# Final RMSNorm handled per token tile, and the overflow branch turned into an If/Else on ScalarE and VectorE

A Trainium2 kernel in raw Bass, reviewed for correctness before it was run.

## The reference

~~~python
import jax, jax.numpy as jnp
from jax import lax
import numpy as np
D_MODEL = 1024
BATCH = 1
SEQ = 256
DEPTH = 2
CHUNK = 64
Q_BLOCK = 128
CONV_WIDTH = 1024
CONV_GROUPS = 16
CONV_K = 3
MLA_HEADS = 16
QK_NOPE = 64
QK_ROPE = 32
V_DIM = 64
Q_LORA = 256
KV_LORA = 128
ROPE_THETA = 10000.0
N_BRANCH = 2
D_FF_DENSE = 2816
N_EXPERTS = 8
TOP_K = 2
D_FF_EXPERT = 1792
N_DENSE = (DEPTH + 1) // 2
N_MOE = DEPTH // 2
EPS = 1e-6
IN_SIZES = (CONV_WIDTH, CONV_WIDTH, CONV_WIDTH, Q_LORA, KV_LORA + QK_ROPE, N_BRANCH * D_MODEL)
IN_COLS = sum(IN_SIZES)
kernel_name = "hybrid_shortconv_mla_moe_trunk"
def rmsnorm(x, g):
    xf = x.astype(jnp.float32)
    inv = lax.rsqrt(jnp.mean(xf * xf, axis=-1, keepdims=True) + EPS)
    return (xf * inv).astype(x.dtype) * g
def rope_tables(positions):
    inv_freq = ROPE_THETA ** (-jnp.arange(0, QK_ROPE, 2, dtype=jnp.float32) / QK_ROPE)
    ang = positions.astype(jnp.float32)[..., None] * inv_freq
    return jnp.cos(ang), jnp.sin(ang)
def apply_rope(t, cos, sin):
    t1, t2 = jnp.split(t, 2, axis=-1)
    cos = cos.astype(t.dtype)
    sin = sin.astype(t.dtype)
    return jnp.concatenate([t1 * cos - t2 * sin, t1 * sin + t2 * cos], axis=-1)
def short_conv_mixer(gate_b, gate_c, u, conv_w, w_out):
    z = gate_c * u
    z = lax.conv_general_dilated(
        z, conv_w.astype(z.dtype), window_strides=(1,), padding=[(CONV_K - 1, 0)],
        dimension_numbers=("NWC", "WIO", "NWC"), feature_group_count=CONV_WIDTH)
    return (gate_b * z) @ w_out
def chunk_causal_attention(q_nope, q_rope, k_nope, k_rope, v):
    B, S, H, _ = q_nope.shape
    n_blk = S // Q_BLOCK
    scale = (QK_NOPE + QK_ROPE) ** -0.5
    k_chunk = jnp.arange(S) // CHUNK
    def to_blocks(t):
        return jnp.moveaxis(t.reshape((B, n_blk, Q_BLOCK) + t.shape[2:]), 1, 0)
    def one_block(args):
        blk, qn, qr = args
        s = (jnp.einsum("bqhd,bkhd->bhqk", qn, k_nope).astype(jnp.float32)
             + jnp.einsum("bqhr,bkr->bhqk", qr, k_rope).astype(jnp.float32)) * scale
        q_chunk = (blk * Q_BLOCK + jnp.arange(Q_BLOCK)) // CHUNK
        mask = k_chunk[None, :] <= q_chunk[:, None]
        s = jnp.where(mask[None, None], s, -jnp.inf)
        p = jax.nn.softmax(s, axis=-1).astype(v.dtype)
        return jnp.einsum("bhqk,bkhd->bqhd", p, v)
    o = lax.map(one_block, (jnp.arange(n_blk), to_blocks(q_nope), to_blocks(q_rope)))
    return jnp.moveaxis(o, 0, 1).reshape(B, S, H, V_DIM)
def mla_mixer(c_q, c_kv_full, cos, sin, g_q, g_kv, w_uq, w_ukv, w_o):
    B, S, _ = c_q.shape
    c_q = rmsnorm(c_q, g_q)
    q = (c_q @ w_uq).reshape(B, S, MLA_HEADS, QK_NOPE + QK_ROPE)
    q_nope = q[..., :QK_NOPE]
    q_rope = apply_rope(q[..., QK_NOPE:], cos[:, :, None, :], sin[:, :, None, :])
    c_kv = rmsnorm(c_kv_full[..., :KV_LORA], g_kv)
    k_rope = apply_rope(c_kv_full[..., KV_LORA:], cos, sin)
    kv = (c_kv @ w_ukv).reshape(B, S, MLA_HEADS, QK_NOPE + V_DIM)
    k_nope = kv[..., :QK_NOPE]
    v = kv[..., QK_NOPE:]
    o = chunk_causal_attention(q_nope, q_rope, k_nope, k_rope, v)
    return o.reshape(B, S, MLA_HEADS * V_DIM) @ w_o
def swiglu(t, w_gate, w_up, w_down):
    return (jax.nn.silu(t @ w_gate) * (t @ w_up)) @ w_down
def moe_swiglu(x, w_router, w_gate, w_up, w_down):
    B, S, D = x.shape
    t = x.reshape(B * S, D)
    logits = (t @ w_router).astype(jnp.float32)
    top_vals, top_idx = lax.top_k(logits, TOP_K)
    top_w = jax.nn.softmax(top_vals, axis=-1)
    gates = jnp.sum(jax.nn.one_hot(top_idx, N_EXPERTS, dtype=jnp.float32) * top_w[..., None], axis=1)
    out = jnp.zeros_like(t)
    for e in range(N_EXPERTS):
        out = out + gates[:, e:e + 1].astype(t.dtype) * swiglu(t, w_gate[e], w_up[e], w_down[e])
    return out.reshape(B, S, D)
def setup_inputs(seed: int = 0) -> dict:
    key = jax.random.key(seed)
    ks = jax.random.split(key, 32)
    def nrm(k, shape, fan_in):
        return jax.random.normal(k, shape, jnp.float32) * (fan_in ** -0.5)
    def gain(k, shape):
        return 1.0 + 0.05 * jax.random.normal(k, shape, jnp.float32)
    x = jax.random.normal(ks[0], (BATCH, SEQ, D_MODEL), jnp.float32)
    offset = jax.random.randint(ks[1], (BATCH,), 0, 64, dtype=jnp.int32) * CHUNK
    positions = offset[:, None] + jnp.arange(SEQ, dtype=jnp.int32)[None, :]
    H = MLA_HEADS
    return {
        "x": x,
        "positions": positions,
        "norm_mix": gain(ks[2], (DEPTH, D_MODEL)),
        "w_in": nrm(ks[3], (DEPTH, D_MODEL, IN_COLS), D_MODEL),
        "b_gate": 0.02 * jax.random.normal(ks[4], (DEPTH, N_BRANCH * D_MODEL), jnp.float32),
        "conv_w": nrm(ks[5], (DEPTH, CONV_K, 1, CONV_WIDTH), CONV_K),
        "w_conv_out": nrm(ks[6], (DEPTH, CONV_WIDTH, D_MODEL), CONV_WIDTH),
        "norm_q": gain(ks[7], (DEPTH, Q_LORA)),
        "norm_kv": gain(ks[8], (DEPTH, KV_LORA)),
        "w_uq": nrm(ks[9], (DEPTH, Q_LORA, H * (QK_NOPE + QK_ROPE)), Q_LORA),
        "w_ukv": nrm(ks[10], (DEPTH, KV_LORA, H * (QK_NOPE + V_DIM)), KV_LORA),
        "w_attn_out": nrm(ks[11], (DEPTH, H * V_DIM, D_MODEL), H * V_DIM),
        "w_mix_out": nrm(ks[12], (DEPTH, D_MODEL, D_MODEL), D_MODEL),
        "norm_ffn": gain(ks[13], (DEPTH, D_MODEL)),
        "dense_w_gate": nrm(ks[14], (N_DENSE, D_MODEL, D_FF_DENSE), D_MODEL),
        "dense_w_up": nrm(ks[15], (N_DENSE, D_MODEL, D_FF_DENSE), D_MODEL),
        "dense_w_down": nrm(ks[16], (N_DENSE, D_FF_DENSE, D_MODEL), D_FF_DENSE),
        "router_w": nrm(ks[17], (N_MOE, D_MODEL, N_EXPERTS), D_MODEL),
        "moe_w_gate": nrm(ks[18], (N_MOE, N_EXPERTS, D_MODEL, D_FF_EXPERT), D_MODEL),
        "moe_w_up": nrm(ks[19], (N_MOE, N_EXPERTS, D_MODEL, D_FF_EXPERT), D_MODEL),
        "moe_w_down": nrm(ks[20], (N_MOE, N_EXPERTS, D_FF_EXPERT, D_MODEL), D_FF_EXPERT),
        "norm_final": gain(ks[21], (D_MODEL,)),
    }
def reference(x, positions, norm_mix, w_in, b_gate, conv_w, w_conv_out, norm_q, norm_kv,
              w_uq, w_ukv, w_attn_out, w_mix_out, norm_ffn, dense_w_gate, dense_w_up,
              dense_w_down, router_w, moe_w_gate, moe_w_up, moe_w_down, norm_final):
    cos, sin = rope_tables(positions)
    split_at = [int(v) for v in np.cumsum(IN_SIZES)[:-1]]
    h = x
    for layer in range(DEPTH):
        xn = rmsnorm(h, norm_mix[layer])
        proj = xn @ w_in[layer]
        gate_b, gate_c, u, c_q, c_kv_full, gate_logits = jnp.split(proj, split_at, axis=-1)
        y_a = short_conv_mixer(gate_b, gate_c, u, conv_w[layer], w_conv_out[layer])
        y_b = mla_mixer(c_q, c_kv_full, cos, sin, norm_q[layer], norm_kv[layer],
                        w_uq[layer], w_ukv[layer], w_attn_out[layer])
        g_a, g_b = jnp.split(jax.nn.sigmoid(gate_logits + b_gate[layer]), N_BRANCH, axis=-1)
        h = h + (g_a * y_a + g_b * y_b) @ w_mix_out[layer]
        xn = rmsnorm(h, norm_ffn[layer])
        i = layer // 2
        if layer % 2 == 0:
            f = swiglu(xn, dense_w_gate[i], dense_w_up[i], dense_w_down[i])
        else:
            f = moe_swiglu(xn, router_w[i], moe_w_gate[i], moe_w_up[i], moe_w_down[i])
        h = h + f
    return rmsnorm(h, norm_final)
_drawn_inputs = setup_inputs
def setup_inputs(seed=0):
    import zlib
    import numpy as np
    out = dict(_drawn_inputs(seed))
    spreads = {}
    factors = {'norm_q': 2.828, 'norm_kv': 3.466}
    for name, (base, spread) in spreads.items():
        noise = np.random.default_rng([zlib.crc32(name.encode()), seed]).standard_normal(out[name].shape)
        drawn = base * np.exp(spread * noise) if base else spread * noise
        out[name] = __import__('jax').numpy.asarray(drawn.astype(out[name].dtype))
    for name, factor in factors.items():
        out[name] = (out[name] * factor).astype(out[name].dtype)
    return out
~~~

## The kernel before

This version passed the check below.

Parts that the change does not touch are left out, as marked.

~~~python
from contextlib import ExitStack
import concourse.bass as bass
import numpy as np
from concourse import mybir
F32 = mybir.dt.float32
F32R = mybir.dt.float32r
I32 = mybir.dt.int32
U32 = mybir.dt.uint32
ACT = mybir.ActivationFunctionType
ALU = mybir.AluOpType
AX = mybir.AxisListType.X
ds = bass.ds
P = 128
D = 1024
KC = D // P
S = 256
NT = S // P
DEPTH = 2
CHUNK = 64
CONV_K = 3
HEADS, NOPE, ROPE, VD = 16, 64, 32, 64
QK = NOPE + ROPE
RH = ROPE // 2
Q_LORA, KV_LORA = 256, 128
LAT = Q_LORA + KV_LORA + ROPE
LC = (Q_LORA + KV_LORA) // P
F_DENSE, F_EXPERT, EXPERTS = 2816, 1792, 8
EPS = 1e-6
THETA = 10000.0
SCALE = float(QK) ** -0.5
MASKED = -1e30
NB = 512
HB = 256
HC = HB // P
SLOT = 2048
G_CHUNKS = ((0, 3), (3, 3), (6, 2))
COL_B, COL_C, COL_U, COL_LAT, COL_G = 0, D, 2 * D, 3 * D, 3 * D + LAT
BLK_LAT, BLK_CU, BLK_B, BLK_GATE0, BLK_UQ, BLK_UKV, BLK_CONV, BLK_GATE, BLK_CONV1, BLK_ATT, BLK_MIX, MIXER = (
    0, 1, 5, 7, 8, 9, 10, 11, 14, 15, 17, 19)
DENSE = F_DENSE // HB
MIX = (0, MIXER + DENSE)
FFN = (MIXER, 2 * MIXER + DENSE)
SLAB_SIZES = tuple(n * NB for _, n in G_CHUNKS)
LAT_SIZES = tuple(n * LAT for _, n in G_CHUNKS)
UQ_SIZES = (2 * NB,) * 3
UKV_SIZES = (2 * NB, NB, NB)
FFN_SIZES = (SLOT,) * 3
# ... lines 48 to 60 left out
GRANULE_AHEAD = {6 * g + s: (BLK_GATE + g + 1, j) for g in range(2) for s, j in ((2, 0), (4, 1), (6, 2))}
# ... lines 62 to 64 left out
GATE_BLK = (BLK_GATE0, BLK_GATE, BLK_GATE + 1, BLK_GATE + 2)
GATE_PAIR = (PAIR_GATE0, PAIR_GATE, PAIR_GATE + 1, PAIR_GATE + 2)
GATE_SLOTS = 6
HALF = F_EXPERT // 2
HN, HK = HALF // 2, HALF // P
FIRST_KEY = 4096.0
GU_N = 2 * KC
STEPS = 2 * EXPERTS
ROUNDS = 2
RAW_SLOTS, W_SLOTS, SLOT_W = 12, 8, 1024
GRANULES = [(r, k, n) for r in range(ROUNDS) for k in range(STEPS + 1) for n in range(GU_N + HK)
            if (k < STEPS if n < GU_N else k > 0)]
SEQ = {g: i for i, g in enumerate(GRANULES)}
PER_ROUND = len(GRANULES) // ROUNDS
def granule_width(n):
    return HALF if n < GU_N else D
PAIRS_E = EXPERTS // 2
SMALL = P // 2
# ... lines 83 to 86 left out
SPLITS = []
for i in range(0, len(GRANULES), 2):
    SPLITS += [(i, 2)] if granule_width(GRANULES[i][2]) == granule_width(GRANULES[i + 1][2]) else [(i, 1), (i + 1, 1)]
SPLIT_OF = {i + x: m for m, (i, n) in enumerate(SPLITS) for x in range(n)}
def slot_history(slots):
    return [i - slots if i >= slots else None for i in range(len(GRANULES))]
H_SLOTS = (2, 3, 4, 5)
def h_slots_read(r, slots):
    return SPLIT_OF[max(i for i in range(PER_ROUND * r, PER_ROUND * (r + 1)) if (i + RAW_SLOTS // 2) % RAW_SLOTS in slots)] + 1
RAW_BEFORE, W_BEFORE = slot_history(RAW_SLOTS), slot_history(W_SLOTS)
BETWEEN = {(STEPS - 1, 20): ("hidden", STEPS - 1, 0)}
# ... lines 98 to 110 left out
BETWEEN_ORDER = [BETWEEN[at] for at in sorted(BETWEEN)]
TURN = {what: i for i, what in enumerate(BETWEEN_ORDER)}
def build_trunk(nc, x, positions, norm_mix, w_in, b_gate, conv_w, w_conv_out, norm_q, norm_kv, w_uq, w_ukv,
# ... lines 114 to 116 left out
    with ctx:
# ... lines 118 to 131 left out
        def sem(name):
            return ctx.enter_context(nc.semaphore(name))
# ... lines 134 to 148 left out
        COL_LAT_GAIN, COL_NORM = DEPTH * CONV_K * KC, DEPTH * (CONV_K * KC + LC)
        NCOL = COL_NORM + 2 * DEPTH * KC
# ... lines 151 to 210 left out
        bank = [ctx.enter_context(nc.psum_tensor(f"bank{i}", [P, NB], F32)) for i in range(8)]
        B_QK, B_S, B_PT, B_O = 4, 5, 6, 7
        B_T = 4
        T_FIRST, T_MIXER1 = (0, 1, 2, 3, 6, 7, 0, 1), (6, 7, 6, 7)
        B_LAT, B_LT = 4, 6
# ... lines 216 to 242 left out
        e_raw_in = [sem(f"e_raw_in{s}") for s in range(RAW_SLOTS)]
        e_hi_made, e_lo_made, e_used, e_silu_made, e_hid_made, e_hid_tr, e_hT_hi_made, e_hT_lo_made = (sem(n) for n in (
            "e_hi_made", "e_lo_made", "e_used", "e_silu_made", "e_hid_made", "e_hid_tr", "e_hT_hi_made", "e_hT_lo_made"))
        logits_made, lmax_made, lexp_made, rw_scaled, hT_act, hT_dve, ones_made, angle_made, sines_made = (sem(n) for n in (
            "logits_made", "lmax_made", "lexp_made", "rw_scaled", "hT_act", "hT_dve", "ones_made", "angle_made", "sines_made"))
        weighed, squared, var_made, weighted, scaled_act, scaled_dve, h_hi_made, h_lo_made, first_columns, order_made, gates_made, gate_tr, gate_in, e_fold_made, e_folded = (sem(n) for n in (
            "weighed", "squared", "var_made", "weighted", "scaled_act", "scaled_dve", "h_hi_made", "h_lo_made", "first_columns", "order_made", "gates_made", "gate_tr", "gate_in", "e_fold_made", "e_folded"))
        down_made, dve_link, pool_link, stored = (sem(n) for n in ("down_made", "dve_link", "pool_link", "stored"))
        B_GU, B_HT = 4, 6
        B_X, B_Y, B_GATE, B_UP = (2, 3), (0, 1), (4, 5), (6, 7)
        B_XHI, B_XLO = (4, 5, 6, 7), (2, 3, 0, 1)
        B_BACK = (4, 5, 6, 7)
        BACK_ORDER = (0, 2, 1, 3)
        OUTS = 1 + PAIRS
        def by_dve(pair, t):
            return pair == PAIR_GATE0 or pair >= PAIR_GATE or (t == 0 and PAIR_UKV <= pair < PAIR_CONV)
        def wait_read(eng, L, pair, t):
            mine = [by_dve(p, t) == by_dve(pair, t) for p in range(PAIRS)]
            eng.wait_ge((dve_out if by_dve(pair, t) else act_out)[t], sum(mine) * L + sum(mine[:pair + 1]))
        def wait_residual(eng, N):
            if N == 0:
                for u in range(2):
                    eng.wait_ge(h_in[u], 16)
            elif N % 2:
                for t in range(NT):
                    wait_read(eng, N // 2, PAIRS - 1, t)
            else:
                eng.wait_ge(h_new, (4, 4 + 4 * PAIRS_E)[N // 2 - 1])
        def tap_col(L, n, c):
            at_col = (L * CONV_K + n) * KC + c
# ... lines 273 to 276 left out
        FIRST = [(c, j, c - c0) for j, (c0, n) in enumerate(G_CHUNKS) for c in range(c0, c0 + n)]
        LAST_OF = {c0 + n - 1: j for j, (c0, n) in enumerate(G_CHUNKS)}
        def norm_gain_col(N, c):
# ... lines 280 to 282 left out
            return cols[:, at_col:at_col + 1]
        def wait_out(eng, L, pair, t):
            if pair == PAIR_UKV and t == 1:
                pair, t = pair + 1, 0
            if t == 0:
                eng.wait_ge(out_made, OUTS * L + 1 + pair + 1)
            else:
                b, j = ((BLK_CU + pair, 2) if pair < PAIR_UQ else (BLK_UQ, pair - PAIR_UQ) if pair < PAIR_UKV else
                        (BLK_UKV, pair - PAIR_UKV - 1) if pair < PAIR_CONV else (BLK_CONV + pair - PAIR_CONV, 2))
                eng.wait_ge(used[j], MIX[L] + b + 1)
        def wait_pair_free(eng, L, pair, t):
            if pair >= 2:
                wait_read(eng, L, pair - 2, t)
        def raw_of(i, n=1):
            at_slot = (i + RAW_SLOTS // 2) % RAW_SLOTS
# ... lines 298 to 313 left out
        def small_both(p):
            return slice(P + 2 * P * (p % 2), 2 * P + 2 * P * (p % 2))
        def wait_x_read(eng, r, what):
            kind, n, q = what
            if kind == "hidden":
                eng.wait_ge(e_hT_lo_made, 2 * (STEPS * r + n) + q + 1)
            elif kind == "tokens_hi":
                eng.wait_ge(x_hi_in, 4 * (EXPERTS // 2 * r + n) + q + 1)
            elif kind == "tokens_lo":
                eng.wait_ge(x_lo_in, 4 * (EXPERTS // 2 * r + n) + q + 1)
            elif kind == "sel":
                eng.wait_ge(selT_in, EXPERTS // 2 * r + n + 1)
            elif kind == "gate":
                eng.wait_ge(gate_in, PAIRS_E * r + n + 1)
            else:
                eng.wait_ge(h_new, 4 + 4 * (PAIRS_E * r + n) + q + 1)
        def second_round(eng, round_of, after=None):
            eng.wait_ge(flag_made, 1)
            over = eng.value_load(flag[0:1, 0:1], min_val=0, max_val=1)
            with eng.If(over > 0):
                round_of(1)
                if after is not None:
                    after()
        block = ctx.enter_context(nc.Block())
        @block.sync
        def _(sp):
            loaded_reg = sp.alloc_register("loaded")
            def load(b, j, first, parts, settled=False):
                at_span_start = isinstance(b, int) and b == first
                before = {FFN[0]: MIX[0], MIX[1]: FFN[0], FFN[1]: MIX[1]}.get(first) if at_span_start else first
                loaded = raw_value(b - 1, j, before) if settled or b >= 1 else None
                if not isinstance(b, int):
                    sp.reg_mov(loaded_reg, loaded)
                    loaded = sp.snap(loaded_reg)
                if settled or b >= 2:
# ... lines 349 to 378 left out
            for L in range(DEPTH):
                B = MIX[L]
# ... lines 381 to 408 left out
                else:
                    def expert_loads(r):
                        experts_at = {}
                        if r:
                            sp.wait_ge(back_made, 4 * PAIRS_E)
                        for i in range(PER_ROUND * r, PER_ROUND * (r + 1)):
                            _, k, n = GRANULES[i]
# ... lines 416 to 425 left out
                                sp.wait_ge(lo_made[s % 6 // 2], MIX[1] + (BLK_MIX, BLK_MIX + 1)[s < RAW_SLOTS // 2] + 1)
                            else:
                                sp.wait_ge(e_lo_made, SPLIT_OF[RAW_BEFORE[i]] + 1)
                            if n < GU_N:
                                w, c, col = (moe_w_gate, moe_w_up)[n // KC][0], n % KC, k % 2 * HALF
                                src = w[ds(experts_at[k // 2], 1), c * P:(c + 1) * P, col:col + HALF]
                            else:
                                row = ((k - 1) % 2 * HK + n - GU_N) * P
                                src = moe_w_down[0][ds(experts_at[(k - 1) // 2], 1), row:row + P, :]
                            sp.dma_start(raw_of(i)[:, 0, :], src.rearrange("o p n -> (o p) n")).then_inc(e_raw_in[i % RAW_SLOTS], 16)
                    expert_loads(0)
                    second_round(sp, expert_loads)
            for u in range(2):
                part = slice(u * NB, (u + 1) * NB)
                for t, scaled in enumerate((scaled_act, scaled_dve)):
                    sp.wait_ge(scaled, u + 1)
                    sp.dma_start(out[0, t * P:(t + 1) * P, part], weighted_sum[:, t, part]).then_inc(stored, 16)
            sp.wait_ge(stored, 16 * 4)
        @block.gpsimd
        def _(pool):
            links = [0]
            def link(ins):
                links[0] += 1
                ins.then_inc(pool_link, 1)
                pool.wait_ge(pool_link, links[0])
            for t in range(NT):
                pool.dma_start(pos_i[:, t:t + 1], positions[0, t * P:(t + 1) * P].rearrange("(p o) -> p o", o=1)).then_inc(pos_in, 16)
# ... lines 453 to 465 left out
            def norm_root(N):
                pool.wait_ge(sq_act, N + 1)
                pool.wait_ge(sq_dve, N + 1)
                link(pool.tensor_scalar(var, sq_sum, 1.0 / D, EPS, ALU.mult, ALU.add))
                pool.tensor_tensor(rstd[N], var, minus_half[:, 0:2], ALU.pow).then_inc(rstd_made, 1)
            norm_root(0)
            pool.dma_start(rwt[:, :].rearrange("p (c e) -> p c e", e=EXPERTS),
                           router_w[0].rearrange("(c p) e -> p c e", p=P)).then_inc(router_in, 16)
            for L in range(DEPTH):
# ... lines 475 to 479 left out
                link(pool.tensor_tensor(lat_rstd, lat_var, minus_half, ALU.pow))
                pool.wait_ge(rstd_made, 2 * L + 1)
                for n in range(2):
                    pool.tensor_tensor(lat_rstd[:, 2 * n:2 * n + 2], lat_rstd[:, 2 * n:2 * n + 2], rstd[2 * L],
# ... lines 484 to 489 left out
                if L == 1:
                    pool.dma_start(gain[:, :], norm_ffn[1].partition_broadcast(P)).then_inc(gain_in, 16)
                    pool.iota(iota_i[:, :], pattern=[[1, S]], base=1, channel_multiplier=0).then_inc(iota_made, 1)
                    link(pool.memset(ones[:, :], 1.0))
                    pool.affine_select(out=tri[:, :], in_=ones[:, :], compare_op=ALU.is_ge, fill=0.0, base=0,
                                       pattern=[[1, P]], channel_multiplier=-1).then_inc(iota_made, 1)
                norm_root(2 * L + 1)
                if L == 0:
                    pool.wait_ge(m_made, 4)
                    for t in range(NT):
                        pool.dma_start(gates[:, t, :], b_gate[1].partition_broadcast(P)).then_inc(bias_in, 16)
            pool.wait_ge(weighed, 2 * NT)
            pool.wait_ge(gain_in, 16)
            pool.dma_start(gain[:, :], norm_final.partition_broadcast(P)).then_inc(gain_in, 16)
            pool.wait_ge(var_made, 1)
            pool.tensor_tensor(rstd[4], var, minus_half[:, 0:2], ALU.pow).then_inc(rstd_made, 1)
        @block.scalar
        def _(act):
            def hi(b, j, n, first, settled=False):
                act.wait_ge(raw_in[j], raw_value(b, j, first))
                if settled or b >= 1:
                    reader, value = free_after(b, j) if isinstance(b, int) else (j, b)
                    act.wait_ge(used[reader], value)
                act.activation(w_hi[:, weight_slot(b, j), 0:n], raw[:, b % 2, j, 0:n], ACT.Copy).then_inc(hi_made[j], 1)
            def his(L, b):
                first = MIX[L] if b < MIXER else FFN[L]
                for j in range(3 if b < MIXER else 2):
                    hi(MIX[L] + b, j, mixer_sizes(b)[j], first)
            def square_tile(N):
                wait_residual(act, N)
                act.activation(xs[:, 0, :], h[:, 0, :], ACT.Square, accum_out=sq_sum[:, 0:1]).then_inc(sq_act, 1)
            def transposed_hi(use, dst, banks=range(4)):
                for n in banks:
# ... lines 523 to 532 left out
            def out_copy(L, pair, dst):
                for t in range(NT):
                    wait_out(act, L, pair, t)
                    act.activation(dst(t), bank[2 * (pair % 2) + t][:, :], ACT.Copy,
                                   scale=rstd[2 * L][:, t:t + 1] if pair < PAIR_UQ else 1.0).then_inc(act_out[t], 1)
            def mixer(L):
                B = MIX[L]
                if L == 0:
                    act.wait_ge(gain0_made, 1)
                    for n in range(4):
                        for c, j, at_c in FIRST[2 * n:2 * n + 2]:
                            act.wait_ge(tr_made if c % 2 else first_tr, n + 1)
                            act.activation(aT_hi[:, c, :], bank[T_FIRST[c]][:, 0:S], ACT.Copy,
                                           scale=norm_gain_col(0, c)).then_inc(tr_hi if c % 2 else first_aT_hi, 1)
                            act.wait_ge(raw_in[LAST_OF[c]] if c in LAST_OF else first_in[c], 16)
                            act.activation(w_hi[:, j, at_c * LAT:(at_c + 1) * LAT], raw[:, 0, j, at_c * LAT:(at_c + 1) * LAT],
# ... lines 549 to 553 left out
                else:
# ... lines 555 to 558 left out
                    his(L, BLK_CU)
                act.wait_ge(rstd_made, 2 * L + 1)
                for t in range(NT):
                    act.wait_ge((out_made, used[2])[t], (OUTS * L + 1, MIX[L] + BLK_LAT + 1)[t])
                    for n, (a, b) in enumerate(((0, Q_LORA), (Q_LORA, Q_LORA + KV_LORA))):
                        act.activation(mixed[:, t, a:b], bank[B_LAT + t][:, a:b], ACT.Square, scale=rstd[2 * L][:, t:t + 1],
                                       accum_out=lat_sq[:, 2 * n + t:2 * n + t + 1]).then_inc(lat_squared, 1)
                for t in range(NT):
                    act.activation(mixed[:, t, LAT - ROPE:LAT], bank[B_LAT + t][:, LAT - ROPE:LAT], ACT.Copy,
                                   scale=rstd[2 * L][:, t:t + 1]).then_inc(lat_scaled, 1)
                if L == 0:
                    hi(B + BLK_CU + 1, 0, SLAB_SIZES[0], B)
                act.wait_ge(lat_rstd_made, 2 * (L + 1))
                for t in range(NT):
                    for n, (a, b) in enumerate(((0, Q_LORA), (Q_LORA, Q_LORA + KV_LORA))):
                        act.activation(mixed[:, t, a:b], bank[B_LAT + t][:, a:b], ACT.Copy,
                                       scale=lat_rstd[:, 2 * n + t:2 * n + t + 1]).then_inc(lat_scaled, 1)
                if L == 0:
                    act.wait_ge(angle_made, 1)
                    act.activation(ang[:, 2:4, :, :], ang[:, 0:2, :, :], ACT.Sin).then_inc(sines_made, 1)
                for p in range(6):
# ... lines 580 to 588 left out
                    if p == 1:
                        for c in range(LC):
                            act.wait_ge(lat_tr, 2 * L + (1 if c < 2 else 2))
                            act.activation(lT_hi[:, c, :], bank[B_LT + c // 2][:, c % 2 * S:(c % 2 + 1) * S], ACT.Copy,
                                           scale=latent_gain_col(L, c)).then_inc(lat_hi, 1)
                    if p == 4:
                        for n in range(4):
# ... lines 596 to 689 left out
            def silu(F, fb):
                for t in range(NT):
                    act.wait_ge((gu_made, used[1])[t], (fb + 1, F + 1)[t])
                    act.activation(sg[:, t, :], bank[B_GU + t][:, 0:HB], ACT.Silu,
                                   scale=rstd[1][:, t:t + 1]).then_inc(silu_made, 1)
            def hidden_hi(fb, dst=hT_hi):
                act.wait_ge(hid_tr, fb + 1)
# ... lines 697 to 714 left out
            F = FFN[0]
            hi(F + 1, 0, SLOT, F, True)
            act.wait_ge(rstd_made, 2)
            silu(F, 0)
            hi(F + 1, 1, SLOT, F, True)
# ... lines 720 to 727 left out
            mixer(1)
            act.wait_ge(rstd_made, 4)
            for t in range(NT):
                act.wait_ge(weighed, 2 + t + 1)
                act.activation(xn_hi[:, t, :], hg[:, t, :], ACT.Copy, scale=rstd[3][:, t:t + 1]).then_inc(xn_hi_made, 1)
            act.wait_ge(lmax_made, 1)
            for t in range(NT):
                act.activation(rt[:, t, 5, 0:1], rt[:, t, 4, 0:1], ACT.Exp, scale=rstd[3][:, t:t + 1]).then_inc(lexp_made, 1)
            expert_hi(6)
            def tokens_of(b):
                return bank[b][:, 0:3 * P].rearrange("p (c s) -> p c s", c=2)
            def pair_hi(r, p, q, b):
                act.wait_ge(x_hi_tr, 4 * (PAIRS_E * r + p) + q + 1)
                dst = xT[:, 2 * q:2 * q + 2, :]
                act.activation(dst[:, :, small_hi(p)], tokens_of(b)[:, :, P:P + SMALL], ACT.Copy)
                act.activation(dst[:, :, 0:P], tokens_of(b)[:, :, 0:P], ACT.Copy).then_inc(x_hi_in, 1)
            def pair_lo(r, p, q, b):
                act.wait_ge(x_lo_tr, 4 * (PAIRS_E * r + p) + q + 1)
                dst = xT[:, 2 * q:2 * q + 2, :]
                act.activation(dst[:, :, small_lo(p)], tokens_of(b)[:, :, P:P + SMALL], ACT.Copy)
                act.activation(dst[:, :, 2 * P:3 * P], tokens_of(b)[:, :, 0:P], ACT.Copy).then_inc(x_lo_in, 1)
            def sel_transposed(r, p, b):
                act.wait_ge(selT_tr, PAIRS_E * r + p + 1)
                act.activation(selT[:, p % 2, :, :], bank[b][:, :].rearrange("p (x s) -> p x s", s=S), ACT.Copy).then_inc(selT_in, 1)
            def slot_gates(r, p, b):
                act.wait_ge(gate_tr, PAIRS_E * r + p + 1)
                act.activation(slot_gate[:, p % 2, :], bank[b][:, 0:2], ACT.Copy).then_inc(gate_in, 1)
            def fold_low(r, k, banks, part):
# ... lines 756 to 778 left out
            def output_hi(r, e):
                act.wait_ge(gate_in, PAIRS_E * r + e // 2 + 1)
                for u in range(2):
                    if e == EXPERTS - 1 and u == 0:
# ... lines 783 to 785 left out
                    act.activation(y_of[e % 2][0][:, u * NB:(u + 1) * NB], bank[B_Y[u]][:, :], ACT.Copy,
                                   scale=slot_gate[:, e // 2 % 2, e % 2:e % 2 + 1]).then_inc(y_hi_made, 1)
            def residual_high(r):
                act.wait_ge(h_new, 4 + 4 * (PAIRS_E * r + PAIRS_E - 1))
                act.wait_ge(e_lo_made, h_slots_read(r, H_SLOTS[0:2]))
                for t in range(NT):
                    act.activation(h_hi[:, t, :], h[:, t, :], ACT.Copy).then_inc(h_hi_made, 1)
            def experts(r):
# ... lines 794 to 805 left out
                        elif kind == "tokens_hi":
                            pair_hi(r, m, q, b)
                        elif kind == "tokens_lo":
                            pair_lo(r, m, q, b)
                        elif kind == "sel":
                            sel_transposed(r, m, b)
                        elif kind == "gate":
                            slot_gates(r, m, b)
                    if (k, n) == (STEPS - 1, GU_N + 3):
                        hidden_hi_half(r, STEPS - 1, 0, B_X[TURN["hidden", STEPS - 1, 0] % 2])
                    if (k, n) == (STEPS, GU_N + 3):
                        residual_high(r)
                def from_banks(k, n):
                    if k < STEPS and is_small(k):
                        if n == KC:
                            fold_low(r, k, B_GATE, 0)
                        elif n == KC + 3:
                            expert_silu(r, k, SMALL)
                        elif n == GU_N:
                            fold_low(r, k, B_UP, 1)
                    elif n == KC:
                        expert_silu(r, k, P)
                for i in range(PER_ROUND * r, PER_ROUND * (r + 1), 2):
                    for x in (i, i + 1):
                        if x == i + 1:
                            from_banks(*GRANULES[x][1:])
                            if x + 1 < PER_ROUND * (r + 1):
                                from_banks(*GRANULES[x + 1][1:])
                        elif x == PER_ROUND * r:
                            from_banks(*GRANULES[x][1:])
                        _, k, n = GRANULES[x]
                        between(k, n)
                        if n == GU_N + HK - 1 and k % 2 == 0:
                            output_hi(r, k // 2 - 1)
                    if i + W_SLOTS < PER_ROUND * (r + 1):
                        expert_hi(i + W_SLOTS)
            experts(0)
            second_round(act, experts, lambda: act.wait_ge(back_made, 8 * PAIRS_E))
            for i, n in enumerate(BACK_ORDER):
                act.wait_ge(back_made, 4 * (PAIRS_E - 1) + i + 1)
                act.activation(hg[:, n // 2, n % 2 * NB:(n % 2 + 1) * NB], bank[B_BACK[n]][:, :], ACT.Square, accum_out=part_sq[:, n // 2, n % 2:n % 2 + 1]).then_inc(squared, 1)
            act.wait_ge(rstd_made, 5)
            for u in range(2):
                act.wait_ge(weighted, 2 * u + 1)
                part = weighted_sum[:, 0, u * NB:(u + 1) * NB]
                act.activation(part, part, ACT.Copy, scale=rstd[4][:, 0:1]).then_inc(scaled_act, 1)
        @block.vector
        def _(dve):
            links = [0]
            def link(*ins):
                for i in ins:
                    links[0] += 1
                    i.then_inc(dve_link, 1)
                dve.wait_ge(dve_link, links[0])
            def lo(b, j, n):
                s = weight_slot(b, j)
                dve.wait_ge(hi_made[j], b + 1)
                dve.tensor_tensor(w_lo[:, s, 0:n], raw[:, b % 2, j, 0:n], w_hi[:, s, 0:n].bitcast(F32),
                                  ALU.subtract).then_inc(lo_made[j], 1)
            def los(L, b):
                for j in range(3 if b < MIXER else 2):
                    lo(MIX[L] + b, j, mixer_sizes(b)[j])
            def square_tile(N):
                wait_residual(dve, N)
                dve.tensor_tensor_reduce(out=xs[:, 1, :], in0=h[:, 1, :], in1=h[:, 1, :], scale=1.0, scalar=0.0,
                                         op0=ALU.mult, op1=ALU.add, accum_out=sq_sum[:, 1:2]).then_inc(sq_dve, 1)
            def final_norm():
                dve.wait_ge(gain_in, 32)
                def weigh_bank(i):
                    q = BACK_ORDER[i]
                    part = slice(q % 2 * NB, (q % 2 + 1) * NB)
                    dve.wait_ge(squared, i + 1)
                    dve.tensor_tensor(weighted_sum[:, q // 2, part], bank[B_BACK[q]][:, :], gain[:, part], ALU.mult).then_inc(weighted, 1)
                for i in range(3):
                    weigh_bank(i)
                dve.wait_ge(squared, 4)
                link(dve.tensor_tensor(var, part_sq[:, :, 0], part_sq[:, :, 1], ALU.add))
                dve.tensor_scalar(var, var, 1.0 / D, EPS, ALU.mult, ALU.add).then_inc(var_made, 1)
                weigh_bank(3)
                dve.wait_ge(rstd_made, 5)
                dve.wait_ge(weighted, 4)
                for u in range(2):
                    part = weighted_sum[:, 1, u * NB:(u + 1) * NB]
                    dve.tensor_scalar(part, part, rstd[4][:, 1:2], None, ALU.mult).then_inc(scaled_dve, 1)
            def transposed_lo(use, dst, dst_hi, banks=range(4)):
                for n in banks:
                    dve.wait_ge(tr_hi, 4 * use + n + 1)
                    dve.tensor_tensor(dst[:, 2 * n:2 * n + 2, :], bank[B_T + n][:, :].rearrange("p (c s) -> p c s", s=S),
                                      dst_hi[:, 2 * n:2 * n + 2, :].bitcast(F32), ALU.subtract).then_inc(tr_lo, 1)
            def residual_lo(N, use, halves, at_bank=(4, 5, 6, 7)):
                for n in (n for u in halves for n in (2 * u, 2 * u + 1)):
                    dve.wait_ge(tr_hi, 4 * use + n + 1)
# ... lines 898 to 929 left out
            def add_down(t, u):
                dve.wait_ge((down_made, used[2])[u], (1, FFN[0] + DENSE)[u])
                part = h[:, t, u * NB:(u + 1) * NB]
                dve.tensor_tensor(part, part, bank[2 * t + u][:, :], ALU.add).then_inc(h_new, 1)
            def mixer(L):
                B = MIX[L]
                def add_bias(g):
                    for t in range(NT):
                        wait_out(dve, L, GATE_PAIR[g], t)
                        part = gates[:, t, g * NB:(g + 1) * NB]
                        dve.scalar_tensor_tensor(out=part, in0=bank[2 * (GATE_PAIR[g] % 2) + t][:, :], scalar=rstd[2 * L][:, t:t + 1],
                                                 in1=part, op0=ALU.mult, op1=ALU.add).then_inc(dve_out[t], 1)
                if L == 0:
                    dve.wait_ge(gain0_tr, 1)
# ... lines 944 to 1176 left out
            F = FFN[0]
# ... lines 1178 to 1201 left out
            def split_tokens(t):
                dve.wait_ge(xn_hi_made, t + 1)
                dve.scalar_tensor_tensor(out=xn_lo[:, t, :], in0=hg[:, t, :], scalar=rstd[3][:, t:t + 1],
                                         in1=xn_hi[:, t, :].bitcast(F32), op0=ALU.mult, op1=ALU.subtract).then_inc(xn_lo_made, 1)
            dve.wait_ge(rstd_made, 4)
            split_tokens(0)
            dve.wait_ge(chosen_made, 1)
# ... lines 1209 to 1240 left out
            def count_overflow():
# ... lines 1242 to 1244 left out
                link(dve.tensor_tensor(small[:, 40:41], small[:, 41:42], small[:, 35:36], ALU.max))
                dve.tensor_copy(flag[:, :], small[:, 40:41]).then_inc(flag_made, 1)
            def output_lo(E):
                e = E % EXPERTS
# ... lines 1249 to 1254 left out
            def add_output(E, q, b):
                dve.wait_ge(back_made, 4 * E + q + 1)
                part = h[:, q // 2, q % 2 * NB:(q % 2 + 1) * NB]
                dve.tensor_tensor(part, part, bank[b][:, :], ALU.add).then_inc(h_new, 1)
            def expert_hidden(r, k, rows):
                if is_small(k):
# ... lines 1261 to 1283 left out
            def experts(r):
                if r:
                    for q, b in enumerate(B_BACK):
                        dve.wait_ge(back_made, 4 * PAIRS_E)
                        dve.tensor_copy(h[:, q // 2, q % 2 * NB:(q % 2 + 1) * NB], bank[b][:, :]).then_inc(h_new, 1)
                choose(r, 0)
# ... lines 1290 to 1315 left out
                            add_output(PAIRS_E * r + m, q, b)
                    if k % 4 == 1 and n == 4 and k < STEPS - 4:
                        dve.wait_ge(selT_tr, EXPERTS // 2 * r + k // 4 + 1)
                        choose(r, k // 4 + 1)
                for i in range(PER_ROUND * r, PER_ROUND * (r + 1)):
                    _, k, n = GRANULES[i]
                    if (k, n) == (STEPS - 1, GU_N - 1):
                        expert_hidden(r, k, SMALL)
                    if (k, n) == (STEPS - 1, GU_N + 1):
                        hidden_lo_half(r, k, 0, B_X[TURN["hidden", k, 0] % 2])
                    if (k, n) == (STEPS, GU_N + 3):
                        residual_low(r)
                    if k < STEPS - 1 and n == (GU_N + 3 if is_small(k) else GU_N - 1):
                        expert_hidden(r, k, SMALL if is_small(k) else P)
                    between(k, n)
                    if n == GU_N + HK - 1 and k % 2 == 0:
                        output_lo(EXPERTS * r + k // 2 - 1)
                    if i % 2 and i + W_SLOTS < PER_ROUND * (r + 1):
                        expert_lo(i - 1 + W_SLOTS)
            experts(0)
            second_round(dve, experts, lambda: dve.wait_ge(back_made, 8 * PAIRS_E))
            final_norm()
        @block.tensor
        def _(pe):
            def product(dst, x_hi, x_lo, b_hi, b_lo, start, stop):
                pe.matmul(dst, x_hi, b_hi, start=start, stop=False)
                pe.matmul(dst, x_hi, b_lo, start=False, stop=False)
                return pe.matmul(dst, x_lo, b_hi, start=False, stop=stop)
            def tile(m, c, t):
                return m[:, c, t * P:(t + 1) * P]
            def w(L, j, c, n, width, m):
                return m[:, weight_slot(MIX[L], j), c * width:c * width + n]
            def slab(L, b, pair, x_hi, x_lo, use=None, after_granule_0=None):
                for j, (c0, nc_) in enumerate(G_CHUNKS):
# ... lines 1350 to 1587 left out
            F = FFN[0]
# ... lines 1589 to 1650 left out
            def bring_back(r, p, q, b, x, start):
# ... lines 1652 to 1658 left out
                if x:
                    last.then_inc(back_made, 1)
            def hidden_half_transposes(r, k, q, b):
                pe.wait_ge(e_hid_made, 2 * (STEPS * r + k) + 2)
# ... lines 1663 to 1679 left out
            def gate_up_granule(r, k, n):
                i, c, p = SEQ[r, k, n], n % KC, k // 4
                if k % 4 == 0 and n in range(0, KC, 2):
                    pe.wait_ge(x_lo_in, 4 * (PAIRS_E * r + p) + c // 2 + 1)
                if n == 0:
                    if k % 4 == 0:
                        pe.wait_ge(x_hi_in, 4 * (PAIRS_E * r + p) + 4)
                    if r or k:
                        pe.wait_ge(e_silu_made, 2 * (STEPS * r + k))
# ... lines 1689 to 1728 left out
            def experts(r):
                pe.wait_ge(sel_made, 2 * EXPERTS * r + 4)
                pe.wait_ge(xn_hi_made, NT)
                if r:
                    pe.wait_ge(h_new, 4 + 4 * PAIRS_E)
                for q, b in enumerate(B_XHI):
                    gather_hi(r, 0, q, b)
# ... lines 1736 to 1738 left out
                def between(k, n):
                    if (k, n) in BETWEEN:
# ... lines 1741 to 1746 left out
                        else:
                            pe.wait_ge(x_lo_in, 4 * (PAIRS_E * r) + 2)
                        if kind == "hidden":
                            hidden_half_transposes(r, m, q, b)
# ... lines 1751 to 1768 left out
                                last_granules(r, k)
                            elif (k, n) != (STEPS, GU_N + HK - 1):
                                down_granule(r, k, n)
                        if k == STEPS and GU_N <= n < GU_N + 4:
                            q = n - GU_N
                            bring_back(r, PAIRS_E - 1, q, B_BACK[q], 0, True)
                        if k < STEPS and is_small(k):
                            if n == KC + 2:
                                add_folded(r, k, B_GATE, 0)
                            elif n == GU_N + 2:
                                add_folded(r, k, B_UP, 1)
                        between(k, n)
                for q in BACK_ORDER:
                    t, part = q // 2, slice(q % 2 * NB, (q % 2 + 1) * NB)
                    pe.wait_ge(h_lo_made, NT * r + t + 1)
                    for part_of_h in (h_hi, h_lo):
                        pe.matmul(bank[B_BACK[q]][:, :], ident_r[:, :], part_of_h[:, t, part], start=False, stop=False)
                for q in BACK_ORDER:
                    bring_back(r, PAIRS_E - 1, q, B_BACK[q], 1, False)
            experts(0)
            second_round(pe, experts)
_INS = ["x", "positions", "norm_mix", "w_in", "b_gate", "conv_w", "w_conv_out", "norm_q", "norm_kv", "w_uq", "w_ukv",
        "w_attn_out", "w_mix_out", "norm_ffn", "dense_w_gate", "dense_w_up", "dense_w_down", "router_w",
        "moe_w_gate", "moe_w_up", "moe_w_down", "norm_final"]
def kernel(**inputs):
    import numpy as _np
    import concourse.bacc as _bacc
    from concourse import mybir as _mybir
    from concourse.bass_utils import run_bass_kernel_spmd as _run
    nc = _bacc.Bacc("TRN2", target_bir_lowering=False, num_devices=1)
    arrays, args = {}, []
    for name in _INS:
        a = _np.ascontiguousarray(inputs[name])
        arrays[f"in_{name}"] = a
        args.append(nc.dram_tensor(f"in_{name}", a.shape, _mybir.dt.from_np(a.dtype), kind="ExternalInput").ap())
    args.append(nc.dram_tensor("out_0", (1, S, D), F32, kind="ExternalOutput").ap())
# ... lines 1805 to 1808 left out
~~~

## The change

The end of the kernel is shortened. The last bring-back and the final norm run in bank order, so each token tile gets its own variance, its own `pow` on GpSimd and its own scaling, and tile 0 can be stored while tile 1 is still being normalised. The division by D moves into the ScalarE square as `scale=D ** -0.5`, which leaves one VectorE add for the variance. ScalarE and VectorE load the overflow flag early, during the last expert's down product, and then branch either straight to the ending or to a second round followed by the ending.

~~~diff
--- before.py
+++ after.py
@@ -251,9 +251,8 @@
         B_GU, B_HT = 4, 6
         B_X, B_Y, B_GATE, B_UP = (2, 3), (0, 1), (4, 5), (6, 7)
         B_XHI, B_XLO = (4, 5, 6, 7), (2, 3, 0, 1)
         B_BACK = (4, 5, 6, 7)
-        BACK_ORDER = (0, 2, 1, 3)
         OUTS = 1 + PAIRS
         def by_dve(pair, t):
             return pair == PAIR_GATE0 or pair >= PAIR_GATE or (t == 0 and PAIR_UKV <= pair < PAIR_CONV)
         def wait_read(eng, L, pair, t):
@@ -326,15 +325,20 @@
             elif kind == "gate":
                 eng.wait_ge(gate_in, PAIRS_E * r + n + 1)
             else:
                 eng.wait_ge(h_new, 4 + 4 * (PAIRS_E * r + n) + q + 1)
-        def second_round(eng, round_of, after=None):
+        def overflow(eng):
             eng.wait_ge(flag_made, 1)
-            over = eng.value_load(flag[0:1, 0:1], min_val=0, max_val=1)
-            with eng.If(over > 0):
+            return eng.value_load(flag[0:1, 0:1], min_val=0, max_val=1)
+        def second_round(eng, round_of):
+            with eng.If(overflow(eng) > 0):
                 round_of(1)
-                if after is not None:
-                    after()
+        def end_or_second_round(eng, over, round_of, end):
+            with eng.If(over < 1):
+                end(0)
+            with eng.Else():
+                round_of(1)
+                end(1)
         block = ctx.enter_context(nc.Block())
         @block.sync
         def _(sp):
             loaded_reg = sp.alloc_register("loaded")
@@ -434,11 +438,11 @@
                                 src = moe_w_down[0][ds(experts_at[(k - 1) // 2], 1), row:row + P, :]
                             sp.dma_start(raw_of(i)[:, 0, :], src.rearrange("o p n -> (o p) n")).then_inc(e_raw_in[i % RAW_SLOTS], 16)
                     expert_loads(0)
                     second_round(sp, expert_loads)
-            for u in range(2):
-                part = slice(u * NB, (u + 1) * NB)
-                for t, scaled in enumerate((scaled_act, scaled_dve)):
+            for t, scaled in enumerate((scaled_act, scaled_dve)):
+                for u in range(2):
+                    part = slice(u * NB, (u + 1) * NB)
                     sp.wait_ge(scaled, u + 1)
                     sp.dma_start(out[0, t * P:(t + 1) * P, part], weighted_sum[:, t, part]).then_inc(stored, 16)
             sp.wait_ge(stored, 16 * 4)
         @block.gpsimd
@@ -500,10 +504,11 @@
                         pool.dma_start(gates[:, t, :], b_gate[1].partition_broadcast(P)).then_inc(bias_in, 16)
             pool.wait_ge(weighed, 2 * NT)
             pool.wait_ge(gain_in, 16)
             pool.dma_start(gain[:, :], norm_final.partition_broadcast(P)).then_inc(gain_in, 16)
-            pool.wait_ge(var_made, 1)
-            pool.tensor_tensor(rstd[4], var, minus_half[:, 0:2], ALU.pow).then_inc(rstd_made, 1)
+            for t in range(NT):
+                pool.wait_ge(var_made, t + 1)
+                pool.tensor_tensor(rstd[4][:, t:t + 1], var[:, t:t + 1], minus_half[:, 0:1], ALU.pow).then_inc(rstd_made, 1)
         @block.scalar
         def _(act):
             def hi(b, j, n, first, settled=False):
                 act.wait_ge(raw_in[j], raw_value(b, j, first))
@@ -814,8 +819,10 @@
                     if (k, n) == (STEPS - 1, GU_N + 3):
                         hidden_hi_half(r, STEPS - 1, 0, B_X[TURN["hidden", STEPS - 1, 0] % 2])
                     if (k, n) == (STEPS, GU_N + 3):
                         residual_high(r)
+                        if r == 0:
+                            over.append(overflow(act))
                 def from_banks(k, n):
                     if k < STEPS and is_small(k):
                         if n == KC:
                             fold_low(r, k, B_GATE, 0)
@@ -838,18 +845,21 @@
                         if n == GU_N + HK - 1 and k % 2 == 0:
                             output_hi(r, k // 2 - 1)
                     if i + W_SLOTS < PER_ROUND * (r + 1):
                         expert_hi(i + W_SLOTS)
+            def end(r):
+                for q in range(4):
+                    act.wait_ge(back_made, 4 * (PAIRS_E * r + PAIRS_E - 1) + q + 1)
+                    act.activation(hg[:, q // 2, q % 2 * NB:(q % 2 + 1) * NB], bank[B_BACK[q]][:, :], ACT.Square, scale=D ** -0.5,
+                                   accum_out=part_sq[:, q // 2, q % 2:q % 2 + 1]).then_inc(squared, 1)
+                act.wait_ge(rstd_made, 5)
+                act.wait_ge(weighted, 2)
+                for u in range(2):
+                    part = weighted_sum[:, 0, u * NB:(u + 1) * NB]
+                    act.activation(part, part, ACT.Copy, scale=rstd[4][:, 0:1]).then_inc(scaled_act, 1)
+            over = []
             experts(0)
-            second_round(act, experts, lambda: act.wait_ge(back_made, 8 * PAIRS_E))
-            for i, n in enumerate(BACK_ORDER):
-                act.wait_ge(back_made, 4 * (PAIRS_E - 1) + i + 1)
-                act.activation(hg[:, n // 2, n % 2 * NB:(n % 2 + 1) * NB], bank[B_BACK[n]][:, :], ACT.Square, accum_out=part_sq[:, n // 2, n % 2:n % 2 + 1]).then_inc(squared, 1)
-            act.wait_ge(rstd_made, 5)
-            for u in range(2):
-                act.wait_ge(weighted, 2 * u + 1)
-                part = weighted_sum[:, 0, u * NB:(u + 1) * NB]
-                act.activation(part, part, ACT.Copy, scale=rstd[4][:, 0:1]).then_inc(scaled_act, 1)
+            end_or_second_round(act, over[0], experts, end)
         @block.vector
         def _(dve):
             links = [0]
             def link(*ins):
@@ -868,22 +878,19 @@
             def square_tile(N):
                 wait_residual(dve, N)
                 dve.tensor_tensor_reduce(out=xs[:, 1, :], in0=h[:, 1, :], in1=h[:, 1, :], scale=1.0, scalar=0.0,
                                          op0=ALU.mult, op1=ALU.add, accum_out=sq_sum[:, 1:2]).then_inc(sq_dve, 1)
-            def final_norm():
+            def end(_):
                 dve.wait_ge(gain_in, 32)
-                def weigh_bank(i):
-                    q = BACK_ORDER[i]
-                    part = slice(q % 2 * NB, (q % 2 + 1) * NB)
-                    dve.wait_ge(squared, i + 1)
-                    dve.tensor_tensor(weighted_sum[:, q // 2, part], bank[B_BACK[q]][:, :], gain[:, part], ALU.mult).then_inc(weighted, 1)
-                for i in range(3):
-                    weigh_bank(i)
-                dve.wait_ge(squared, 4)
-                link(dve.tensor_tensor(var, part_sq[:, :, 0], part_sq[:, :, 1], ALU.add))
-                dve.tensor_scalar(var, var, 1.0 / D, EPS, ALU.mult, ALU.add).then_inc(var_made, 1)
-                weigh_bank(3)
-                dve.wait_ge(rstd_made, 5)
+                for t in range(NT):
+                    for u in range(2):
+                        if u:
+                            dve.wait_ge(squared, 2 * t + 2)
+                            dve.tensor_scalar(var[:, t:t + 1], part_sq[:, t, 0:1], part_sq[:, t, 1:2], EPS, ALU.add, ALU.add).then_inc(var_made, 1)
+                        part = slice(u * NB, (u + 1) * NB)
+                        dve.wait_ge(squared, 2 * t + u + 1)
+                        dve.tensor_tensor(weighted_sum[:, t, part], bank[B_BACK[2 * t + u]][:, :], gain[:, part], ALU.mult).then_inc(weighted, 1)
+                dve.wait_ge(rstd_made, 6)
                 dve.wait_ge(weighted, 4)
                 for u in range(2):
                     part = weighted_sum[:, 1, u * NB:(u + 1) * NB]
                     dve.tensor_scalar(part, part, rstd[4][:, 1:2], None, ALU.mult).then_inc(scaled_dve, 1)
@@ -1324,18 +1331,20 @@
                     if (k, n) == (STEPS - 1, GU_N + 1):
                         hidden_lo_half(r, k, 0, B_X[TURN["hidden", k, 0] % 2])
                     if (k, n) == (STEPS, GU_N + 3):
                         residual_low(r)
+                        if r == 0:
+                            over.append(overflow(dve))
                     if k < STEPS - 1 and n == (GU_N + 3 if is_small(k) else GU_N - 1):
                         expert_hidden(r, k, SMALL if is_small(k) else P)
                     between(k, n)
                     if n == GU_N + HK - 1 and k % 2 == 0:
                         output_lo(EXPERTS * r + k // 2 - 1)
                     if i % 2 and i + W_SLOTS < PER_ROUND * (r + 1):
                         expert_lo(i - 1 + W_SLOTS)
+            over = []
             experts(0)
-            second_round(dve, experts, lambda: dve.wait_ge(back_made, 8 * PAIRS_E))
-            final_norm()
+            end_or_second_round(dve, over[0], experts, end)
         @block.tensor
         def _(pe):
             def product(dst, x_hi, x_lo, b_hi, b_lo, start, stop):
                 pe.matmul(dst, x_hi, b_hi, start=start, stop=False)
@@ -1777,14 +1786,14 @@
                                 add_folded(r, k, B_GATE, 0)
                             elif n == GU_N + 2:
                                 add_folded(r, k, B_UP, 1)
                         between(k, n)
-                for q in BACK_ORDER:
+                for q in range(4):
                     t, part = q // 2, slice(q % 2 * NB, (q % 2 + 1) * NB)
                     pe.wait_ge(h_lo_made, NT * r + t + 1)
                     for part_of_h in (h_hi, h_lo):
                         pe.matmul(bank[B_BACK[q]][:, :], ident_r[:, :], part_of_h[:, t, part], start=False, stop=False)
-                for q in BACK_ORDER:
+                for q in range(4):
                     bring_back(r, PAIRS_E - 1, q, B_BACK[q], 1, False)
             experts(0)
             second_round(pe, experts)
 _INS = ["x", "positions", "norm_mix", "w_in", "b_gate", "conv_w", "w_conv_out", "norm_q", "norm_kv", "w_uq", "w_ukv",
~~~

## The check

The check is the build for the chip, then a run in the instruction-level simulator with its race detector on. The run must end, and the outputs must be finite and agree with the reference within bounds. The ways it can end:

A. it passes
B. a data race: two accesses to the same memory (SBUF, PSUM or DRAM) that nothing orders, a PSUM bank conflict among them
C. a semaphore race: a wait that different increments can meet, or an increment or clear that is not ordered with a wait and can change what the wait sees
D. deadlock or hang: instructions wait on each other for ever, whether the build finds the cycle, the simulator stops, or the run times out
E. NaN or inf turns up in an output or on the way
F. wrong values: finite, but they differ from the reference by more than the check allows
G. a read of memory that was never written or still holds another tile's data, or an access out of bounds
H. the build refuses the kernel: no space, an operand or instruction that the hardware rules do not allow, or a check of the builder such as low-precision accumulation
I. the chip stops the program with an error

## The review, before the run

**Early flag load (least trusted).** ScalarE and VectorE now call `overflow(...)` at `(STEPS, GU_N + 3)`, right after `residual_high` and `residual_low`.
- VectorE produces `flag_made` itself, in `count_overflow`. If that call came later in VectorE's stream, the wait would never end.
- The granule loop shown has no `count_overflow` call, and nothing stands between `experts(0)` and the branch. The call must therefore lie in the left-out setup or in `between`. The flag needs only expert counts, which exist before the first gather, so an early call is likely.
- ScalarE waits on VectorE here, but VectorE's flag does not need ScalarE's later work.
- `over` is bound before `experts(0)` runs, and `if r == 0` keeps the second trace from appending again.

**If/Else.** `eng.If(over < 1)` compares a loaded value as `over > 0` did. `eng.Else()` is new in the code shown, so builder acceptance is a small risk. The ending is traced in both arms and runs once. The old `link(...)` after the branch is gone, so no Python link count crosses the branch.

**`back_made`.** PE increments it once per `bring_back` with x=1. ScalarE waits for `4 * (PAIRS_E * r + PAIRS_E - 1) + q + 1`, which is 13 to 16 for r=0 and 29 to 32 for r=1. PE's loop now also runs q = 0, 1, 2, 3, so each count names bank 4+q.

**PSUM banks 4 to 7.**
- PE finishes bank 4+q before ScalarE squares it.
- VectorE reads `bank[B_BACK[2 * t + u]]` after `squared >= 2 * t + u + 1`, when ScalarE has left that bank.
- The engines then work on different banks, so no collision arises.
- Each bank is still opened by the x=0 bring-back with `start=True`, so the new order cannot clear another group.
- The identity matmuls wait for `NT * r + t + 1`, which is correct in either order.

**`part_sq`, `var`, `var_made`.**
- For tile t VectorE waits for `squared >= 2 * t + 2`, so both partial sums are written.
- `var_made` reaches 1 and then 2. GpSimd waits for `t + 1` and touches only column t.
- VectorE's write of column 1 and GpSimd's read of column 0 are different bytes.
- The older GpSimd read of `var` in `norm_root(3)` is ordered by VectorE's `rstd_made, 4` wait.

**`rstd_made`.** Four norms give 4, and the ending adds 5 and 6. ScalarE uses column 0 after 5, and VectorE uses column 1 after 6. VectorE issues both variance instructions before waiting for 6, and ScalarE issues all four squares before waiting for 5. There is no cycle.

**`weighted_sum`.** The order is (0,0), (0,1), (1,0), (1,1). ScalarE's `weighted, 2` covers both halves of tile 0, and VectorE waits for 4 before scaling tile 1 in place. SP stores tile 0 after `scaled_act` reaches 1 and 2, and tile 1 after `scaled_dve` does. `stored` ends at 64, as waited.

**Reuse of memory.** The first write to `weighted_sum` still follows the first final bring-back. PE has then read all of `h_hi` and `h_lo`. Later bring-backs read only the y buffers and `selT`, and the old order already required `weighted_sum` not to overlap those. `hg` is scratch at this point, as before. `gain` is still guarded by `gain_in, 32`.

**Numerics.** `D ** -0.5` is exactly 1/32, so the squares sum to the mean. `ALU.add, ALU.add` with the second partial sum and EPS gives mean + EPS. Exponent −0.5 follows. The result differs only in rounding.

**Operands.** `part_sq[:, t, 0:1]` and `var[:, t:t + 1]` are [P, 1] fp32, and a pointer scalar with an immediate is legal. Both SBUF inputs should start in the same partition quadrant.

**Names.** All visible uses of `BACK_ORDER` and `final_norm` are replaced, and the left-out lines are unlikely to hold another.

A 0.87, B 0.02, C 0.01, D 0.04, E 0.005, F 0.015, G 0.01, H 0.025, I 0.005.

Forecast: A

## The result

The version passed the check. It also gave the right result on a Trainium2 chip.

## An earlier try

An earlier version of this change failed with a data race:

~~~text
PsumBankConflict: PSUM bank conflict (core 0): Activation READ(bank4) and the earlier DVE READ(bank4) both use PSUM bank 4, partitions 0-31, and nothing orders them: the earlier instruction is DVE instruction #982 and engine Activation is only synchronized with DVE instructions through #980. Two engines may not access one 2048-byte PSUM bank within the same 32-partition quadrant at the same time, reads included and whether or not their bytes overlap (here partitions 0-127 on DVE and 0-127 on Activation): the bank is one single-ported RAM per partition and the hardware does not arbitrate. On trn2 the NEFF runs to completion and NRT reports TRAINIUM_NC_ERROR_TYPE_PSUM_COLLISION (NRT_EXEC_COMPLETED_WITH_ERR, code 1004), a colliding read can return corrupted data and a colliding Activation or DVE write is mostly dropped; measured for every pairing of a PE write, an Activation read or write and a DVE read or write in one block, clean across quadrants and across banks. Order the two with a semaphore wait, or put them on different banks. (neuron-cc's scheduler fences such pairs, in a pass concourse does not run; Tile serializes the accesses to each PSUM bank.)
[cut]
~~~

From that version to this one:

~~~diff
--- before.py
+++ after.py
@@ -873,37 +873,33 @@
                 dve.tensor_tensor(w_lo[:, s, 0:n], raw[:, b % 2, j, 0:n], w_hi[:, s, 0:n].bitcast(F32),
                                   ALU.subtract).then_inc(lo_made[j], 1)
             def los(L, b):
                 for j in range(3 if b < MIXER else 2):
                     lo(MIX[L] + b, j, mixer_sizes(b)[j])
             def square_tile(N):
                 wait_residual(dve, N)
                 dve.tensor_tensor_reduce(out=xs[:, 1, :], in0=h[:, 1, :], in1=h[:, 1, :], scale=1.0, scalar=0.0,
                                          op0=ALU.mult, op1=ALU.add, accum_out=sq_sum[:, 1:2]).then_inc(sq_dve, 1)
-            def end(r):
+            def end(_):
                 dve.wait_ge(gain_in, 32)
                 for t in range(NT):
                     for u in range(2):
-                        if (t, u) == (1, 1):
-                            mean_square(1)
+                        if u:
+                            dve.wait_ge(squared, 2 * t + 2)
+                            dve.tensor_scalar(var[:, t:t + 1], part_sq[:, t, 0:1], part_sq[:, t, 1:2], EPS, ALU.add, ALU.add).then_inc(var_made, 1)
                         part = slice(u * NB, (u + 1) * NB)
-                        dve.wait_ge(back_made, 4 * (PAIRS_E * r + PAIRS_E - 1) + 2 * t + u + 1)
+                        dve.wait_ge(squared, 2 * t + u + 1)
                         dve.tensor_tensor(weighted_sum[:, t, part], bank[B_BACK[2 * t + u]][:, :], gain[:, part], ALU.mult).then_inc(weighted, 1)
-                    if t == 0:
-                        mean_square(0)
                 dve.wait_ge(rstd_made, 6)
                 dve.wait_ge(weighted, 4)
                 for u in range(2):
                     part = weighted_sum[:, 1, u * NB:(u + 1) * NB]
                     dve.tensor_scalar(part, part, rstd[4][:, 1:2], None, ALU.mult).then_inc(scaled_dve, 1)
-            def mean_square(t):
-                dve.wait_ge(squared, 2 * t + 2)
-                dve.tensor_scalar(var[:, t:t + 1], part_sq[:, t, 0:1], part_sq[:, t, 1:2], EPS, ALU.add, ALU.add).then_inc(var_made, 1)
             def transposed_lo(use, dst, dst_hi, banks=range(4)):
                 for n in banks:
                     dve.wait_ge(tr_hi, 4 * use + n + 1)
                     dve.tensor_tensor(dst[:, 2 * n:2 * n + 2, :], bank[B_T + n][:, :].rearrange("p (c s) -> p c s", s=S),
                                       dst_hi[:, 2 * n:2 * n + 2, :].bitcast(F32), ALU.subtract).then_inc(tr_lo, 1)
             def residual_lo(N, use, halves, at_bank=(4, 5, 6, 7)):
                 for n in (n for u in halves for n in (2 * u, 2 * u + 1)):
                     dve.wait_ge(tr_hi, 4 * use + n + 1)
                     for x in range(2):
~~~

## Which parts matter

Each of these was run through the same check:

- the change without its part at lines 504 to 818 (from `pool.wait_ge(var_made, 1)`) of the kernel before: was refused by the build ("IndexError: list index out of range /   line 1811, in kernel: build_trunk(nc, *args) /   line 510, in build_trunk: @block.scalar")

## Why

**Banks 4 to 7 at the end.** ScalarE squares each bank and VectorE weighs the same bank by the gain. Both need the bank, and PE must have finished it first.

ScalarE waits for `back_made` at `4 * (PAIRS_E * r + PAIRS_E - 1) + q + 1`. That is 13, 14, 15, 16 in the first ending and 29 to 32 in the second. PE's loop runs q = 0 to 3 in the same order, so each count names bank 4+q.

VectorE does not wait for PE directly. It waits on `dve.wait_ge(squared, 2 * t + u + 1)`, which ScalarE raises when the square of exactly that bank is complete. So the order on each bank is PE, ScalarE, VectorE. While VectorE reads one bank, ScalarE has finished with it and is on a later one or past all four.

The earlier try decides this place. There VectorE waited on `back_made` with the same count as ScalarE. On bank 4 both readers were released by one event, and nothing ordered them against each other. The race detector reported `Activation READ(bank4)` against a VectorE read of bank 4. Both accesses are reads, and that is no excuse: the Trainium skill's page "PSUM — Partial Sum Buffer" lists ScalarE read with VectorE read among the measured collisions. `B_BACK[0]` is 4, so the report fits the first bank of the ending. The shown difference between the two versions is this wait and the place of the variance step.

**Variance.** `part_sq[:, t, 0:1]` and `part_sq[:, t, 1:2]` are read after `squared` reaches 2t+2, so both squares of the tile are complete. The old code needed `link(...)` between two dependent VectorE instructions. The new code does the work in one `tensor_scalar`, so no read-after-write on one engine remains in the variance. The scale `D ** -0.5` is 1/32, and its square is the 1/D that was removed.

**Counts of `rstd_made`.** Four norms give 4. GpSimd's loop raises it to 5 for column 0 and to 6 for column 1. ScalarE reads column 0 after 5 and VectorE reads column 1 after 6. One joint `pow` with a wait for 6 left in place would have left VectorE waiting for ever (not run).

**`weighted_sum`.** VectorE writes both halves of tile 0 first, so ScalarE's `weighted, 2` covers them. VectorE waits for 4 before it scales tile 1. SP stores a half only after its `scaled_act` or `scaled_dve` count.

**The early flag.** `over.append(overflow(act))` runs while `experts(0)` is traced, and `over[0]` is read afterwards. The run without the part at lines 504 to 818 ended in `IndexError: list index out of range` under `@block.scalar`. That fits an `over` list that stayed empty, so the branch depends on the append. The VectorE block has the same construction. The flag must be made earlier in VectorE's stream than its own wait; the call of `count_overflow` lies in left-out lines, and the checked run, which passed, shows that it is.

**What is not settled.** Nothing shown says whether the overflow flag was set in the checked run, so the `Else` arm with the second round may not have executed. The left-out part covers both GpSimd's loop and the append, and the build stopped at once, so it tells nothing about the per-tile `pow`.

## On a chip

A simulator pass leaves real timing open, and a PSUM collision on the chip can corrupt reads while the program still runs to its end, as the PSUM skill page and the tool message both say. Here the version also gave the right result on a Trainium2 chip. Whether that run took the second-round arm is not shown.

## The review in hindsight

The forecast was right. The step that decided it is in the PSUM paragraph: VectorE reads each bank after `squared >= 2 * t + u + 1`, "when ScalarE has left that bank". That line separates this version from the earlier try that failed.

The early flag load was named as least trusted, which is fair, since the call that makes the flag lies in left-out lines. The place where a slip had broken an earlier version of this change was the pair of readers on one bank. The review closed that place with the right wait, in one of five short points. It did not say that a wait on `back_made` in VectorE, which would order both readers behind PE, would still leave the two readers unordered.

The counts 13 to 16 and 29 to 32, the 5 and 6 of `rstd_made` and the order of `weighted_sum` were worked out and hold. The flag's place in left-out lines was argued from the code around it, and the checked run, which passed, bears it out.

## What to carry to other kernels

When two engines read one PSUM bank that a third engine filled, a wait on the filler orders neither reader against the other. Check that one reader waits for the other's completion on that bank, since two reads of one bank and quadrant at the same time also collide. When a loop over banks is reordered, recount on every engine which bank each semaphore value names. A value gathered while one function is traced and used after it must be put there by every block that uses it.
